# A change to a kernel

A Trainium2 kernel in Tile. Each change is traced through the code before it is run; then its result is given, and at the end why.

## The inputs

From the reference program:

~~~python
D_MODEL = 1024
BATCH = 1
SEQ = 128
DEPTH = 2
DEC_BATCH = 1
DEC_SEQ = 256
PAST_LEN = 128
GRID_W = 64
N_MIXERS = 2
N_ATTN_LAYERS = (DEPTH + 1) // 2
N_SSM_LAYERS = DEPTH // 2
N_MOD = 9
D_FF = 2816
MLA_HEADS = 16
Q_LORA = 512
KV_LORA = 256
QK_NOPE = 64
QK_ROPE = 32
V_HEAD = 64
QK_HEAD = QK_NOPE + QK_ROPE
MLA_IN = Q_LORA + KV_LORA + QK_ROPE
CACHE_DIM = KV_LORA + QK_ROPE
ROPE_BASE = 10000.0
Q_BLOCK = 128
SSM_EXPAND = 2
D_INNER = SSM_EXPAND * D_MODEL
SSM_HEADDIM = 64
SSM_HEADS = D_INNER // SSM_HEADDIM
SSM_GROUPS = 4
D_STATE = 128
CONV_W = 5
CONV_DIM = D_INNER + 2 * SSM_GROUPS * D_STATE
SSM_IN = D_INNER + CONV_DIM + 2 * SSM_HEADS
CHUNK = 128
EPS = 1e-6
kernel_name = 'hybrid_mla_ssd_prefix_diffusion_step'
~~~

The reference program's inputs, by name, type and shape:

~~~text
x_prompt: float32 [1, 128, 1024]
x_sample: float32 [1, 256, 1024]
cache_mla: float32 [1, 1, 128, 288]
state_ssm: float32 [1, 1, 2, 32, 64, 128]
c: float32 [1, 1024]
c_ctx: float32 [1024]
mod_w: float32 [2, 1024, 9216]
mod_b: float32 [2, 9216]
norm_g: float32 [2, 3, 1024]
ffn_w_in: float32 [2, 2, 1024, 5632]
ffn_w_out: float32 [2, 2, 2816, 1024]
mla_w_in: float32 [1, 1024, 800]
mla_q_norm: float32 [1, 512]
mla_kv_norm: float32 [1, 256]
mla_wq_b: float32 [1, 512, 1536]
mla_wkv_b: float32 [1, 256, 2048]
mla_wo: float32 [1, 1024, 1024]
ssm_w_in: float32 [1, 1024, 5184]
ssm_conv_w: float32 [1, 5, 3072]
ssm_conv_b: float32 [1, 3072]
ssm_dt_bias: float32 [1, 2, 32]
ssm_a_log: float32 [1, 2, 32]
ssm_d: float32 [1, 2, 32]
ssm_norm_g: float32 [1, 2048]
ssm_w_out: float32 [1, 2048, 1024]
final_norm_g: float32 [1024]
~~~

## The kernel

This version passes the check below.

~~~python
import math
from contextlib import ExitStack
import concourse.bass as bass
import concourse.tile as tile
from concourse import mybir
from concourse._compat import with_exitstack
F32 = mybir.dt.float32
F32R = mybir.dt.float32r
AF = mybir.ActivationFunctionType
ALU = mybir.AluOpType
AX = mybir.AxisListType
P = 128
D = 1024
KT = 8
NCTX = 128
NLAT = 256
NTOK = 384
NX = 386
DFF = 2816
NFF = 22
HEADS = 16
SHEADS = 32
NTAU = 16
EPS = 1e-6
ATT_SCALE = 1.0 / math.sqrt(96.0)
SEGS = ((0, 0, NCTX), (1, NCTX, NTOK))
UNIT = 8
HEAD = 3
FFN_UNITS = 66
N_UNITS = 4 * FFN_UNITS + 27 + 57
MOD_SECS = 18
_CST = {}
_off = 0
for _name, _n in (("modb", 144), ("norm_g", 48), ("final_g", 8), ("q_norm", 4), ("kv_norm", 2),
                  ("conv_w", 120), ("conv_b", 24), ("dt_bias", 1), ("a_log", 1), ("d0", 16), ("d1", 16),
                  ("ssm_g", 16), ("cc", 16)):
    _CST[_name] = (_off, _off + _n)
    _off += _n
N_CST = _off
_TAB = {}
_off = 0
for _name, _n in (("ident", 128), ("ones", 128), ("triu", 128), ("tril", 128), ("sup", 128), ("slo", 128)):
    _TAB[_name] = (_off, _off + _n)
    _off += _n
N_TAB = _off
@with_exitstack
def kernel_body(ctx, tc, xT_d, wstream, mod01, modw, crow_d, cst_d, tab_d, rope_d, ckvT_d, krT_d, h0_d,
                            y_d, cache_d, state_d, keys):
    nc = tc.nc
    mm = nc.tensor.matmul
    tt = nc.vector.tensor_tensor
    stt = nc.vector.scalar_tensor_tensor
    ts = nc.vector.tensor_scalar
    act = nc.scalar.activation
    pers = ctx.enter_context(tc.tile_pool(name="pers", bufs=1, reuse_waits="tile"))
    psum = ctx.enter_context(tc.tile_pool(name="psum", bufs=7, space=bass.MemoryType.PSUM))
    psmod = ctx.enter_context(tc.tile_pool(name="psmod", bufs=1, space=bass.MemoryType.PSUM))
    def bank(name):
        return psum.tile([P, 512], F32, tag="ps", name=name)
    cst = pers.tile([P, N_CST], F32, tag="cst", name="cst")
    tab = pers.tile([P, N_TAB], F32, tag="tab", name="tab")
    xT = pers.tile([P, KT, NTOK], F32, tag="xT", name="xT")
    xh = pers.tile([P, KT, NX], F32R, tag="xh", name="xh")
    xl = pers.tile([P, KT, NX], F32R, tag="xl", name="xl")
    mod = pers.tile([P, 144, 2], F32, tag="mod", name="mod")
    gs = pers.tile([P, KT, 2], F32, tag="gs", name="gs")
    hg = pers.tile([P, KT, 2], F32, tag="hg", name="hg")
    cst32 = pers.tile([P, KT, 32], F32, tag="cst32", name="cst32")
    acc = pers.tile([P, NTOK], F32, tag="acc", name="acc")
    rext = pers.tile([P, NX], F32, tag="rext", name="rext")
    dg = pers.tile([P, NTOK], F32, tag="dg", name="dg")
    def C(name, i=0, n=1):
        a = _CST[name][0] + i
        return cst[:, a:a + n]
    def T(name):
        a, b = _TAB[name]
        return tab[:, a:b]
    nc.sync.dma_start(cst, cst_d)
    nc.vector.memset(cst32, 0.0)
    nc.vector.memset(rext, 1.0)
    raws, his, los = {}, {}, {}
    pos = [0]
    def stream_dma(u):
        if u >= N_UNITS:
            return
        raws[u] = pers.tile([P, 1024], F32, tag="raw", name=f"raw{u}", bufs=4)
        nc.sync.dma_start(raws[u], wstream[u])
    def stream_split(u):
        if u >= N_UNITS:
            return
        his[u] = pers.tile([P, 1024], F32R, tag="whi", name=f"whi{u}", bufs=3)
        los[u] = pers.tile([P, 1024], F32R, tag="wlo", name=f"wlo{u}", bufs=3)
        nc.scalar.copy(his[u], raws[u])
        tt(out=los[u], in0=raws[u], in1=his[u], op=ALU.subtract)
        raws.pop(u)
        stream_dma(u + 4)
    def stream_used(u):
        his.pop(u)
        los.pop(u)
        stream_split(u + 3)
    def wmm(out, key, rh, rl, start, stop):
        u, c = divmod(pos[0], UNIT)
        pos[0] += 1
        keys.append(key)
        wh, wl = his[u][:, c * P:(c + 1) * P], los[u][:, c * P:(c + 1) * P]
        mm(out, wl, rh, start=start, stop=False)
        mm(out, wh, rl, start=False, stop=False)
        mm(out, wh, rh, start=False, stop=stop)
        if c == UNIT - 1:
            stream_used(u)
    def mod_round(r, pool):
        raw = pool.tile([P, KT, 512], F32, tag="mod01", name=f"mod01_{r}", bufs=4)
        for i in range(4):
            nc.sync.dma_start(raw[:, 2 * i:2 * i + 2, :], mod01[r][:, 2 * i:2 * i + 2, :])
        def run():
            ks = slice(2 * r, 2 * r + 2)
            ps = psmod.tile([P, 512], F32, tag="psmod", name=f"psmod_{r}")
            for kt in range(KT):
                g = kt % 4
                mm(ps[32 * g:32 * g + 32, :], cst32[:, kt, :], raw[:, kt, :], start=(kt < 4), stop=(kt >= 4),
                   tile_position=(0, 32 * g))
            sb = pool.tile([P, 512], F32, tag="modsb", name=f"modsb_{r}", bufs=2)
            nc.scalar.copy(sb, ps)
            yield
            pt = bank("modT")
            for q in range(4):
                nc.tensor.transpose(pt[:, q * P:(q + 1) * P], sb[:, q * P:(q + 1) * P], T("ident"))
            red = pool.tile([P, 4, 2], F32, tag="modred", name=f"modred_{r}", bufs=2)
            nc.vector.tensor_reduce(out=red, in_=pt.rearrange("p (b g z) -> p b z g", b=4, g=4)[:, :, 0:2, :],
                                    axis=AX.X, op=ALU.add)
            dst = mod[:, 0:2 * KT, :].rearrange("p (c k) s -> p c k s", c=2)
            mb = C("modb", 0, 2 * KT).rearrange("p (c k) -> p c k", c=2)
            for i in range(2):
                tt(out=dst[:, :, ks, i], in0=red[:, :, i].rearrange("p (c k) -> p c k", c=2), in1=mb[:, :, ks], op=ALU.add)
            prep_scale(0, 0, ks)
            prep_shift(0, 0, ks)
            for kt in (2 * r, 2 * r + 1):
                prep_x(kt)
            yield
        return run()
    silu_d = tc.dram_tile([2, 1024], F32, name="silu_d")
    def mod_steps(a, b, pool, junk):
        raw, steps = {}, []
        if a == b:
            return steps
        crow = pool.tile([P, 2, 1024], F32, tag="crow", name="crow")
        def load(n):
            if a + n < b:
                raw[n] = pool.tile([P, 1024], F32, tag="modraw", name=f"modraw{n}", bufs=2)
                nc.sync.dma_start(raw[n], modw[(a + n) // KT - 2, (a + n) % KT])
        def begin():
            for n in range(2):
                load(n)
            nc.gpsimd.dma_start(crow, silu_d.partition_broadcast(P))
        def step(n, s):
            j = a + n
            nc.vector.tensor_tensor_reduce(out=junk(), in0=raw[n], in1=crow[:, s, :], scale=1.0, scalar=C("modb", j),
                                           op0=ALU.mult, op1=ALU.add, accum_out=mod[:, j, s:s + 1])
            if s:
                raw.pop(n)
                load(n + 2)
        for n in range(b - a):
            for s in range(2):
                steps.append((1, lambda n=n, s=s: step(n, s)))
        steps.insert(0, (0, begin))
        return steps
    class Fill:
        def __init__(self, steps, slots, skip=0):
            self.steps, self.slots, self.at, self.done = list(steps), slots - skip, -skip, 0
            self.total = sum(w for w, _ in steps)
        def __call__(self, rest=False):
            self.at += 1
            upto = self.total * self.at / self.slots
            while self.steps and (rest or self.done + self.steps[0][0] <= upto + 1e-6):
                w, go = self.steps.pop(0)
                go()
                self.done += w
    def sec(layer, s):
        a = (layer * 9 + s) * KT
        return mod[:, a:a + KT, :]
    def rstd(sq, inv_n, out):
        ps = bank("rs")
        for c in range(3):
            mm(ps[:, c:c + 1], sq[:, c * P:(c + 1) * P], T("ones")[:, 0:1], start=True, stop=True)
        v, r, w = (pers.tile([P, 3], F32, tag=f"rs{i}", name=f"rs{i}", bufs=2) for i in range(3))
        ts(out=v, in0=ps[:, 0:3], scalar1=inv_n, scalar2=EPS, op0=ALU.mult, op1=ALU.add)
        act(r, v, AF.Sqrt)
        nc.vector.reciprocal(r, r)
        stt(out=w, in0=r, scalar=-0.5, op0=ALU.mult, in1=r, op1=ALU.mult)
        tt(out=w, in0=w, in1=v, op=ALU.mult)
        stt(out=r, in0=w, scalar=1.5, op0=ALU.add, in1=r, op1=ALU.mult)
        for c in range(3):
            ts(out=dg[:, c * P:(c + 1) * P], in0=T("ident"), scalar1=r[:, c:c + 1], scalar2=None, op0=ALU.mult)
        def spread():
            pb = bank("rb")
            mm(pb[:, :NTOK], T("ones"), dg, start=True, stop=True)
            nc.scalar.copy(out, pb[:, :NTOK])
        return spread
    def prep_scale(layer, sub, ks=slice(0, KT)):
        sc = sec(layer, 3 * sub + 1)
        g = C("norm_g", (layer * 3 + sub) * KT, KT)
        for s in range(2):
            stt(out=gs[:, ks, s], in0=sc[:, ks, s], scalar=1.0, op0=ALU.add, in1=g[:, ks], op1=ALU.mult)
    def prep_shift(layer, sub, ks=slice(0, KT)):
        sh = sec(layer, 3 * sub)[:, ks]
        nc.scalar.copy(xh[:, ks, NTOK:NX], sh)
        tt(out=xl[:, ks, NTOK:NX], in0=sh, in1=xh[:, ks, NTOK:NX], op=ALU.subtract)
    def prep_x(kt):
        for s, a, b in SEGS:
            act(xh[:, kt, a:b], xT[:, kt, a:b], AF.Copy, scale=gs[:, kt, s:s + 1])
        for s, a, b in SEGS:
            stt(out=xl[:, kt, a:b], in0=xT[:, kt, a:b], scalar=gs[:, kt, s:s + 1], op0=ALU.mult,
                in1=xh[:, kt, a:b], op1=ALU.subtract)
    def square(kt, first, room=None):
        if first:
            act(acc, xT[:, kt, :], AF.Square)
        else:
            sq = pers.tile([P, NTOK], F32, tag="sq", name=f"sq{kt}", bufs=2) if room is None else room
            act(sq, xT[:, kt, :], AF.Square)
            tt(out=acc, in0=acc, in1=sq, op=ALU.add)
    def norm_stat():
        return rstd(acc, 1.0 / D, rext[:, 0:NTOK])
    def in_first_pair(keyf, m0, m1):
        p0, p1 = bank("in0"), bank("in1")
        spread = None
        for m, ps in ((m0, p0), (m1, p1)):
            for k in range(KT - 1):
                wmm(ps[:, :NX], keyf(m, k), xh[:, k, :], xl[:, k, :], k == 0, False)
            if m == m0:
                spread = norm_stat()
        for m, ps in ((m0, p0), (m1, p1)):
            k = KT - 1
            wmm(ps[:, :NX], keyf(m, k), xh[:, k, :], xl[:, k, :], False, True)
        return p0, p1, spread
    def in_tile(keyf, m):
        ps = bank("in")
        for k in range(KT):
            wmm(ps[:, :NX], keyf(m, k), xh[:, k, :], xl[:, k, :], k == 0, k == KT - 1)
        return ps
    def residual(m, ps, gate, nxt, room=None):
        for s, a, b in SEGS:
            stt(out=xT[:, m, a:b], in0=ps[:, a:b], scalar=gate[:, m, s:s + 1], op0=ALU.mult,
                in1=xT[:, m, a:b], op1=ALU.add)
        if nxt != "final":
            prep_x(m)
        square(m, m == 0, room)
    def next_prep(nxt):
        if nxt != "final":
            prep_scale(*nxt)
            prep_shift(*nxt)
    def ffn_key(layer, which):
        return lambda m, k: ("fi", layer, which, m, k)
    def head_mm(keyf, tiles, k0):
        for m, ps in tiles:
            for k in (k0, k0 + 1):
                wmm(ps[:, :NX], keyf(m, k), xh[:, k, :], xl[:, k, :], k == 0, k == KT - 1)
    def ffn(layer, which, mods, nxt, head=None):
        sub = 0 if which == 0 else 2
        with tc.tile_pool(name=f"ffn{layer}{which}", bufs=1, reuse_waits="tile") as fp:
            ah = fp.tile([P, NFF, NTOK], F32R, tag="ah", name="ah")
            al = fp.tile([P, NFF, NTOK], F32R, tag="al", name="al")
            work = [None]
            steps = mod_steps(mods[0], mods[2], fp, lambda: work[0][:, 0:1024])
            cut = 2 * (mods[1] - mods[0]) + 1
            slots, skip = (2 * (NFF - HEAD) - 1, 2) if head is not None else (2 * NFF - 3, 4)
            fill_in, fill_out = Fill(steps[:cut], slots, skip), Fill(steps[cut:], 4 * KT - 3)
            keyf = ffn_key(layer, which)
            def evac(j, pg, pu):
                w = work[0] = fp.tile([P, 1024 + 2 * NX + NTOK], F32, tag="work", name=f"work{j}", bufs=2)
                g, u, sg = w[:, 1024:1024 + NX], w[:, 1024 + NX:1024 + 2 * NX], w[:, 1024 + 2 * NX:]
                tt(out=g, in0=pg[:, :NX], in1=rext, op=ALU.mult)
                tt(out=u, in0=pu[:, :NX], in1=rext, op=ALU.mult)
                for s, a, b in SEGS:
                    act(sg[:, a:b], g[:, a:b], AF.Silu, bias=g[:, NTOK + s:NTOK + s + 1])
                for s, a, b in SEGS:
                    stt(out=sg[:, a:b], in0=u[:, a:b], scalar=u[:, NTOK + s:NTOK + s + 1], op0=ALU.add,
                        in1=sg[:, a:b], op1=ALU.mult)
                nc.scalar.copy(ah[:, j, :], sg)
                nc.gpsimd.tensor_tensor(out=al[:, j, :], in0=sg, in1=ah[:, j, :], op=ALU.subtract)
            if head is not None:
                head_mm(keyf, head[0:2], KT - 2)
                spread = norm_stat()
                head_mm(keyf, head[2:], KT - 2)
                spread()
                for j in range(HEAD):
                    evac(j, head[2 * j][1], head[2 * j + 1][1])
                first = HEAD
            else:
                pg0, pu0, spread = in_first_pair(keyf, 0, NFF)
                first = 1
            for j in range(first, NFF):
                pg = in_tile(keyf, j)
                fill_in()
                if head is None and j == 1:
                    spread()
                pu = in_tile(keyf, NFF + j)
                if head is None and j == 1:
                    evac(0, pg0, pu0)
                evac(j, pg, pu)
                fill_in()
            fill_in(True)
            gate = sec(layer, 3 * sub + 2)
            ts(out=hg, in0=gate, scalar1=0.5, scalar2=None, op0=ALU.mult)
            next_prep(nxt)
            for m in range(KT):
                ps = bank("fo")
                work[0] = fp.tile([P, 1024 + 2 * NX + NTOK], F32, tag="work", name=f"workout{m}", bufs=2)
                for k in range(NFF):
                    wmm(ps[:, :NTOK], ("fo", layer, which, m, k), ah[:, k, :], al[:, k, :], k == 0, k == NFF - 1)
                    if k in (4, 9, 14, 19):
                        fill_out()
                residual(m, ps, hg, nxt, work[0][:, 1024:1024 + NTOK])
            fill_out(True)
    def mla(mods, nxt):
        layer = 0
        with ExitStack() as st:
            mp = st.enter_context(tc.tile_pool(name="mla", bufs=1, reuse_waits="tile"))
            def keyf(m, k):
                return ("mi", m, k)
            def mt(shape, tag, bufs, dt=F32):
                return mp.tile(shape, dt, tag=tag, name=tag, bufs=bufs)
            def et(shape, tag, bufs):
                return ep.tile(shape, F32, tag=tag, name=tag, bufs=bufs)
            def lt(shape, tag):
                return lp.tile(shape, F32, tag=tag, name=tag, bufs=2)
            ckvh, ckvl = mt([P, 2, 512], "ckvh", 1, F32R), mt([P, 2, 512], "ckvl", 1, F32R)
            qph, qpl = mt([P, 4, NTOK], "qph", 1, F32R), mt([P, 4, NTOK], "qpl", 1, F32R)
            oh, ol = mt([P, KT, NTOK], "oh", 1, F32R), mt([P, KT, NTOK], "ol", 1, F32R)
            kext = [mt([P, 512], f"kext{i}", 1) for i in range(4)]
            vt = mt([P, 4, 1024], "vt", 1)
            rq = mt([P, NTOK], "rqt", 1)
            early = st.enter_context(ExitStack())
            ep = early.enter_context(tc.tile_pool(name="mlaearly", bufs=1, reuse_waits="tile"))
            cck = et([P, 2, NCTX], "cck", 1)
            nc.gpsimd.dma_start(cck, ckvT_d)
            krot = et([P, NTOK], "krot", 1)
            nc.gpsimd.dma_start(rq, rope_d[:, 0])
            nc.gpsimd.dma_start(krot, rope_d[:, 1])
            for i in range(4):
                nc.gpsimd.dma_start(kext[i][64:128, 384:512], krT_d)
            def evac(ps):
                t = et([P, NX], "t", 2)
                tt(out=t, in0=ps[:, :NX], in1=rext, op=ALU.mult)
                return t
            def biased(out, t):
                for s, a, b in SEGS:
                    act(out[:, a:b], t[:, a:b], AF.Identity, bias=t[:, NTOK + s:NTOK + s + 1])
            *pk, spread = in_first_pair(keyf, 4, 5)
            pr = in_tile(keyf, 6)
            spread()
            pq0 = in_tile(keyf, 0)
            nc.scalar.copy(ckvh[:, :, 384:512], cck)
            tt(out=ckvl[:, :, 384:512], in0=cck, in1=ckvh[:, :, 384:512], op=ALU.subtract)
            kva = et([P, 2, NTOK], "kva", 1)
            kacc = et([P, NTOK], "kacc", 1)
            qacc = et([P, NTOK], "qacc", 1)
            kr = et([P, NTOK], "krt", 1)
            def square_into(total, x, first):
                if first:
                    act(total, x, AF.Square)
                else:
                    sq = pers.tile([P, NTOK], F32, tag="sq", name="sqm", bufs=2)
                    act(sq, x, AF.Square)
                    tt(out=total, in0=total, in1=sq, op=ALU.add)
            def q_a(i, ps):
                qa = et([P, NTOK], "qa", 2)
                biased(qa, evac(ps))
                square_into(qacc, qa, i == 0)
                act(qph[:, i, :], qa, AF.Copy, scale=C("q_norm", i))
                stt(out=qpl[:, i, :], in0=qa, scalar=C("q_norm", i), op0=ALU.mult, in1=qph[:, i, :],
                    op1=ALU.subtract)
            def q_mm(pq, h, ks):
                for k in ks:
                    wmm(pq[:, :NTOK], ("q", h, k), qph[:, k, :], qpl[:, k, :], k == 0, k == 3)
            def q_scale(ps):
                q = mt([P, NTOK], "qt", 4)
                tt(out=q, in0=ps[:, :NTOK], in1=rq, op=ALU.mult)
                return q
            for i in range(2):
                biased(kva[:, i, :], evac(pk[i]))
                square_into(kacc, kva[:, i, :], i == 0)
            biased(kr, evac(pr))
            q_a(0, pq0)
            for i in (1, 2):
                q_a(i, in_tile(keyf, i))
            spread = rstd(kacc, 1.0 / 256.0, kacc)
            q_a(3, in_tile(keyf, 3))
            pq = [bank("q"), bank("q")]
            for ks in (range(3), (3,)):
                for h in (0, 1):
                    q_mm(pq[h], h, ks)
            spread()
            for i in range(2):
                stt(out=kva[:, i, :], in0=kva[:, i, :], scalar=C("kv_norm", i), op0=ALU.mult, in1=kacc, op1=ALU.mult)
                nc.scalar.copy(ckvh[:, i, 0:NTOK], kva[:, i, :])
                tt(out=ckvl[:, i, 0:NTOK], in0=kva[:, i, :], in1=ckvh[:, i, 0:NTOK], op=ALU.subtract)
            spread = rstd(qacc, 1.0 / 512.0, qacc)
            nc.gpsimd.dma_start(cache_d[0:256, :].rearrange("(a p) t -> p a t", p=P), kva[:, :, 0:NCTX])
            nc.gpsimd.dma_start(cache_d[256:288, :], kr[0:32, 0:NCTX])
            tt(out=kr, in0=kr, in1=krot, op=ALU.mult)
            nc.vector.tensor_copy(krot[0:64, :], kr[64:128, :])
            tt(out=krot[64:128, :], in0=kr[0:64, :], in1=krot[0:64, :], op=ALU.add)
            for i in range(4):
                nc.gpsimd.tensor_copy(kext[i][64:128, 0:NTOK], krot[64:128, :])
            for h in (2, 3):
                pq.append(bank("q"))
                q_mm(pq[h], h, range(4))
            spread()
            tt(out=rq, in0=qacc, in1=rq, op=ALU.mult)
            for half in range(2):
                u = pos[0] // UNIT
                for c in range(UNIT):
                    keys.append(("v", half, c))
                pos[0] += UNIT
                for g in range(4):
                    ps = bank("v")
                    for k in range(2):
                        sh, sl = ckvh[:, k, g * P:(g + 1) * P], ckvl[:, k, g * P:(g + 1) * P]
                        wh, wl = his[u][:, k * 512:(k + 1) * 512], los[u][:, k * 512:(k + 1) * 512]
                        mm(ps, sh, wl, start=(k == 0), stop=False)
                        mm(ps, sl, wh, start=False, stop=False)
                        mm(ps, sh, wh, start=False, stop=(k == 1))
                    if g % 2:
                        nc.scalar.copy(vt[:, g, half * 512:(half + 1) * 512], ps)
                    else:
                        nc.vector.tensor_copy(vt[:, g, half * 512:(half + 1) * 512], ps)
                stream_used(u)
                if half == 0:
                    qs0 = [q_scale(pq[h]) for h in range(4)]
            def kq(p, qs):
                ps = bank("k")
                for k in range(2):
                    wmm(ps, ("k", p, k), ckvh[:, k, :], ckvl[:, k, :], k == 0, k == 1)
                kb = (2 * p) % 4
                nc.scalar.copy(kext[kb][0:64, :], ps[0:64, :])
                nc.scalar.copy(kext[kb + 1][0:64, :], ps[64:128, :])
                if qs is None:
                    qs = []
                    for h in (0, 1):
                        pqh = bank("q")
                        q_mm(pqh, 2 * p + h, range(4))
                        qs.append(q_scale(pqh))
                return qs
            def scores(h, q):
                kx = kext[h % 4]
                s0, s1 = bank("s0"), bank("s1")
                mm(s0[:, 0:384], q[:, 128:256], kx[:, 128:512], start=True, stop=True)
                mm(s0[:, 384:512], q[:, 0:128], kx[:, 0:128], start=True, stop=True)
                mm(s1[:, 0:384], q[:, 256:384], kx[:, 128:512], start=True, stop=True)
                parts = ((s0[:, 0:384], 0, 384), (s1[:, 0:384], 384, 768), (s0[:, 384:512], 768, 896))
                mx, sm = lt([P, 4], "mx"), lt([P, 4], "sm")
                pt = work[0] = lt([P, 896 + 1024], "p")
                for i, (s, a, b) in enumerate(parts):
                    nc.vector.tensor_reduce(out=mx[:, i:i + 1], in_=s, axis=AX.X, op=ALU.max)
                ts(out=mx[:, 0:3], in0=mx[:, 0:3], scalar1=-ATT_SCALE, scalar2=None, op0=ALU.mult)
                for i, (s, a, b) in enumerate(parts):
                    act(pt[:, a:b], s, AF.Exp, bias=mx[:, i:i + 1], scale=ATT_SCALE, accum_out=sm[:, i:i + 1])
                nc.vector.reciprocal(sm[:, 0:3], sm[:, 0:3])
                for i, (s, a, b) in enumerate(parts):
                    ts(out=pt[:, a:b], in0=pt[:, a:b], scalar1=sm[:, i:i + 1], scalar2=None, op0=ALU.mult)
                return pt
            def transposes(pt):
                ta, tb = bank("ta"), bank("tb")
                for kt in range(3):
                    for qi in range(2):
                        dst = ta[:, kt * 256 + qi * P:kt * 256 + (qi + 1) * P] if kt < 2 else tb[:, qi * P:(qi + 1) * P]
                        nc.tensor.transpose(dst, pt[:, qi * 384 + kt * P:qi * 384 + (kt + 1) * P], T("ident"))
                nc.tensor.transpose(tb[:, 256:384], pt[:, 768:896], T("ident"))
                pT = lt([P, 896], "pT")
                nc.scalar.copy(pT[:, 0:512], ta)
                nc.vector.tensor_copy(pT[:, 512:896], tb[:, 0:384])
                return pT
            def pv(p, pTs):
                ps = bank("pv")
                for i in range(4):
                    for h in range(2):
                        rows = ps[64 * h:64 * h + 64]
                        c = (2 * p + h) * 64
                        if i < 3:
                            mm(rows[:, 128:384], vt[:, i + 1, c:c + 64], pTs[h][:, 256 * i:256 * i + 256],
                               start=(i == 0), stop=(i == 2))
                        else:
                            mm(rows[:, 0:128], vt[:, 0, c:c + 64], pTs[h][:, 768:896], start=True, stop=True)
                nc.scalar.copy(oh[:, p, :], ps[:, 0:NTOK])
                tt(out=ol[:, p, :], in0=ps[:, 0:NTOK], in1=oh[:, p, :], op=ALU.subtract)
            early.close()
            lp = st.enter_context(tc.tile_pool(name="mlaloop", bufs=1, reuse_waits="tile"))
            work = [None]
            fill = Fill(mod_steps(mods[0], mods[1], lp, lambda: work[0][:, 896:]), HEADS // 2 - 1, 1)
            prev = None
            for p in range(HEADS // 2):
                qs = kq(p, qs0[2 * p:2 * p + 2] if p < 2 else None)
                new = []
                pTs = []
                for h in range(2):
                    if prev is not None:
                        pTs.append(transposes(prev[h]))
                    new.append(scores(2 * p + h, qs[h]))
                if prev is not None:
                    pv(p - 1, pTs)
                prev = new
                fill()
            fill(True)
            next_prep(nxt)
            gate = sec(layer, 5)
            pso = [bank(f"wo{m}") for m in range(4)]
            def wo(m, ks):
                for k in ks:
                    wmm(pso[m][:, :NTOK], ("o", m, k), oh[:, k, :], ol[:, k, :], k == 0, k == KT - 1)
            wo(0, range(7))
            pTs = [transposes(prev[h]) for h in range(2)]
            wo(1, range(7))
            pv(HEADS // 2 - 1, pTs)
            wo(2, range(7))
            wo(3, range(7))
            for m in range(4):
                wo(m, (7,))
                residual(m, pso[m], gate, nxt)
            for m in range(4, KT):
                pso.append(bank(f"wo{m}"))
                wo(m, range(KT))
                residual(m, pso[m], gate, nxt)
    def ssm(nxt):
        layer = 1
        outer = ExitStack()
        op_ = outer.enter_context(tc.tile_pool(name="ssmo", bufs=1, reuse_waits="tile"))
        inner = ExitStack()
        yz = op_.tile([P, NTAU, NTOK], F32, tag="yz", name="yz")
        yacc = op_.tile([P, NTOK], F32, tag="yacc", name="yacc")
        dsum = op_.tile([P, NTAU], F32, tag="dsum", name="dsum")
        sp = inner.enter_context(tc.tile_pool(name="ssmi", bufs=1, reuse_waits="tile"))
        cum_d = tc.dram_tile([64, NTOK], F32, name="cum_d")
        ecum_d = tc.dram_tile([64, NLAT], F32, name="ecum_d")
        def mt(shape, tag, bufs=1, dt=F32):
            return sp.tile(shape, dt, tag=tag, name=tag, bufs=bufs)
        def keyf(m, k):
            return ("si", m, k)
        MZ, MX, MB, MC, MDT = 0, 16, 32, 36, 40
        dtt = mt([P, NTOK], "dtt")
        e1, e2, e3 = mt([P, NTOK], "e1"), mt([P, NTOK], "e2"), mt([P, NTOK], "e3")
        ubuf = [mt([P, 390], f"u{i}") for i in range(2)]
        for u in ubuf:
            nc.gpsimd.memset(u, 0.0)
        tt(out=dsum, in0=C("d0", 0, 16), in1=C("d1", 0, 16), op=ALU.add)
        mcol = mt([P, 1], "mcol")
        nc.vector.memset(mcol, 1.0)
        act(mcol[64:128, :], C("a_log")[64:128, :], AF.Exp)
        ts(out=mcol[64:128, :], in0=mcol[64:128, :], scalar1=-1.0, scalar2=None, op0=ALU.mult)
        def evac(ps):
            t = mt([P, NX], "t", 2)
            tt(out=t, in0=ps[:, :NX], in1=rext, op=ALU.mult)
            return t
        nconv = [0]
        def conv(ps, ci, out):
            t = evac(ps)
            u = ubuf[nconv[0] % 2]
            nconv[0] += 1
            for s, a, b in SEGS:
                act(u[:, a + 2 + 2 * s:b + 2 + 2 * s], t[:, a:b], AF.Identity, bias=t[:, NTOK + s:NTOK + s + 1])
            ca = mt([P, NX], "ca", 2)
            act(ca, u[:, 0:NX], AF.Identity, bias=C("conv_b", ci), scale=C("conv_w", ci * 5))
            for k in range(1, 5):
                stt(out=ca, in0=u[:, k:k + NX], scalar=C("conv_w", ci * 5 + k), op0=ALU.mult, in1=ca, op1=ALU.add)
            act(out[:, 0:128], ca[:, 0:128], AF.Silu)
            act(out[:, 128:384], ca[:, 130:386], AF.Silu)
        pdt, pb, spread = in_first_pair(keyf, MDT, MB)
        pc0 = in_tile(keyf, MC)
        spread()
        px0 = in_tile(keyf, MX)
        t = evac(pdt)
        db = mt([P, 2], "db")
        ts(out=db, in0=t[:, NTOK:NX], scalar1=C("dt_bias"), scalar2=None, op0=ALU.add)
        for s, a, b in SEGS:
            ts(out=dtt[:, a:b], in0=t[:, a:b], scalar1=db[:, s:s + 1], scalar2=None, op0=ALU.add)
        stt(out=e1, in0=dtt, scalar=-1.0, op0=ALU.mult, in1=dtt, op1=ALU.max)
        act(e1, e1, AF.Exp, scale=-1.0)
        ts(out=e2, in0=e1, scalar1=1.0, scalar2=None, op0=ALU.add)
        act(e3, e2, AF.Ln)
        stt(out=e2, in0=e2, scalar=-1.0, op0=ALU.add, in1=e1, op1=ALU.subtract)
        ts(out=e1, in0=e1, scalar1=0.5, scalar2=-1.0, op0=ALU.mult, op1=ALU.add)
        tt(out=e2, in0=e2, in1=e1, op=ALU.mult)
        stt(out=dtt, in0=dtt, scalar=0.0, op0=ALU.max, in1=e2, op1=ALU.add)
        tt(out=dtt, in0=dtt, in1=e3, op=ALU.add)
        ts(out=dtt, in0=dtt, scalar1=mcol, scalar2=None, op0=ALU.mult)
        grp = {}
        def group_tiles(g, pbk=None, pck=None):
            bT, cT = mt([P, NTOK], "bT", 2), mt([P, NTOK], "cT", 2)
            conv(in_tile(keyf, MB + g) if pbk is None else pbk, 16 + g, bT)
            conv(in_tile(keyf, MC + g) if pck is None else pck, 20 + g, cT)
            grp[g] = [bT, cT]
        def group_post(g):
            bT, cT = grp[g]
            pt = bank("btok")
            for c in range(3):
                nc.tensor.transpose(pt[:, c * P:(c + 1) * P], bT[:, c * P:(c + 1) * P], T("ident"))
            btok = mt([P, NTOK], "btok", 2)
            nc.scalar.copy(btok, pt[:, 0:NTOK])
            pc = bank("cb")
            for c in range(3):
                mm(pc[:, c * P:(c + 1) * P], bT[:, c * P:(c + 1) * P], cT[:, c * P:(c + 1) * P], start=True, stop=True)
            cb = mt([P, 2, NTOK], "cb", 2)
            for d, name in ((0, "triu"), (1, "tril")):
                for c in range(3):
                    tt(out=cb[:, d, c * P:(c + 1) * P], in0=pc[:, c * P:(c + 1) * P], in1=T(name), op=ALU.mult)
            grp[g] = [bT, cT, btok, cb]
        dtok = mt([P, 3, P], "dtok")
        cumt = mt([P, 3, 64], "cumt")
        dcy = mt([P, 2, 3, 32], "dcy")
        ncum = mt([P, 3, 32], "ncum")
        def dt_post():
            pt = bank("dtT")
            for c in range(3):
                nc.tensor.transpose(pt[:, c * P:(c + 1) * P], dtt[:, c * P:(c + 1) * P], T("ident"))
            nc.vector.tensor_copy(dtok.rearrange("p a b -> p (a b)"), pt[:, 0:NTOK])
            pr = bank("cumr")
            for c in range(3):
                da = dtok[:, c, 64:128]
                mm(pr[0:32, c * P:(c + 1) * P], da[:, 0:32], T("triu"), start=True, stop=True)
                mm(pr[32:64, c * P:(c + 1) * P], da[:, 32:64], T("tril"), start=True, stop=True)
            cumr, ecumr = mt([64, NTOK], "cumr"), mt([64, NLAT], "ecumr")
            nc.vector.tensor_copy(cumr, pr[0:64, 0:NTOK])
            nc.sync.dma_start(cum_d, cumr)
            act(ecumr, pr[0:64, NCTX:NTOK], AF.Exp)
            nc.scalar.dma_start(ecum_d, ecumr)
            pc = bank("cum")
            for d, (incl, rest) in enumerate((("triu", "slo"), ("tril", "sup"))):
                cols = slice(64 + 32 * d, 96 + 32 * d)
                o = 192 + 96 * d
                for c in range(3):
                    mm(pc[:, c * 64 + 32 * d:c * 64 + 32 * d + 32], T(incl), dtok[:, c, cols], start=True, stop=True)
                mm(pc[:, o:o + 32], T(rest), dtok[:, 0, cols], start=True, stop=True)
                mm(pc[:, o + 32:o + 64], T(rest), dtok[:, 1 + d, cols], start=True, stop=True)
                mm(pc[:, o + 64:o + 96], T("ones"), dtok[:, 1 + d, cols], start=True, stop=True)
            nc.vector.tensor_copy(cumt.rearrange("p a b -> p (a b)"), pc[:, 0:192])
            act(dcy.rearrange("p a b c -> p (a b c)"), pc[:, 192:384], AF.Exp)
            for d in range(2):
                for ci, c in enumerate((0, 1 + d)):
                    tt(out=dcy[:, d, ci, :], in0=dcy[:, d, ci, :], in1=dtok[:, c, 32 * d:32 * d + 32], op=ALU.mult)
            ts(out=ncum, in0=cumt[:, :, 32:64], scalar1=-1.0, scalar2=None, op0=ALU.mult)
        xc, bc, h0, cp, xtk, xw, gm = {}, {}, {}, {}, {}, {}, {}
        def loads(*taus):
            for tau in taus:
                bc[tau] = mt([P, 2, 2, NTOK], "bc", 2)
                for d in range(2):
                    src = cum_d[d * 32 + 2 * tau:d * 32 + 2 * tau + 2, :]
                    nc.sync.dma_start(bc[tau][:, d], src.partition_broadcast(P))
            for tau in taus:
                cp[tau] = mt([P, 2, 2, NLAT], "cp", 2)
                for d in range(2):
                    src = ecum_d[d * 32 + 2 * tau:d * 32 + 2 * tau + 2, :]
                    nc.sync.dma_start(cp[tau][:, d], src.partition_broadcast(P))
                h0[tau] = mt([P, 2, P], "h0", 2)
                nc.sync.dma_start(h0[tau], h0_d[:, :, tau * P:(tau + 1) * P])
        def mwork(tau):
            b = bc[tau]
            g = tau // 4
            cT, cb = grp[g][1], grp[g][3]
            for d in range(2):
                for h in range(2):
                    nc.gpsimd.tensor_tensor(out=cp[tau][:, d, h, :], in0=cp[tau][:, d, h, :], in1=cT[:, NCTX:NTOK],
                                            op=ALU.mult)
            for h in range(2):
                i = 2 * tau + h
                for c in range(3):
                    sl = slice(c * P, (c + 1) * P)
                    act(b[:, 1, h, sl], b[:, 1, h, sl], AF.Identity, bias=ncum[:, c, i:i + 1])
                    stt(out=b[:, 0, h, sl], in0=b[:, 0, h, sl], scalar=cumt[:, c, i:i + 1], op0=ALU.subtract,
                        in1=b[:, 1, h, sl], op1=ALU.min)
            act(b[:, 0], b[:, 0], AF.Exp)
            for h in range(2):
                tt(out=gm[tau][:, h, :], in0=b[:, 0, h, :], in1=gm[tau][:, h, :], op=ALU.mult)
        def xtok(tau):
            pt = bank("xt")
            for c in range(3):
                nc.tensor.transpose(pt[:, c * P:(c + 1) * P], xc[tau][:, c * P:(c + 1) * P], T("ident"))
            xt = mt([P, 3, 2, 64], "xtk", 2)
            nc.scalar.copy(xt.rearrange("p a b c -> p (a b c)"), pt[:, 0:NTOK])
            w = mt([P, 2, 2, P], "xw", 2)
            for d in range(2):
                for ci, c in enumerate((0, 1 + d)):
                    nc.gpsimd.tensor_tensor(out=w[:, d, ci, :].rearrange("p (h q) -> p h q", h=2), in0=xt[:, c],
                                            in1=dcy[:, d, ci, 2 * tau:2 * tau + 2].unsqueeze(2).to_broadcast([P, 2, 64]), op=ALU.mult)
            xtk[tau], xw[tau] = xt, w
            cb = grp[tau // 4][3]
            gm[tau] = mt([P, 2, NTOK], "gm", 2)
            for h in range(2):
                i = 2 * tau + h
                nc.gpsimd.tensor_tensor(
                    out=gm[tau][:, h, :].rearrange("p (c i) -> p c i", c=3),
                    in0=cb[:, 0, :].rearrange("p (c i) -> p c i", c=3),
                    in1=dtok[:, :, i:i + 1].to_broadcast([P, 3, P]), op=ALU.mult)
                for c in range(3):
                    sl = slice(c * P, (c + 1) * P)
                    stt(out=gm[tau][:, h, sl], in0=cb[:, 1, sl], scalar=dtok[:, c, 32 + i:33 + i], op0=ALU.mult,
                        in1=gm[tau][:, h, sl], op1=ALU.add)
        def silu_z(pz):
            tz = evac(pz)
            zs = mt([P, NTOK], "zs", 3)
            for s, a, b in SEGS:
                act(zs[:, a:b], tz[:, a:b], AF.Silu, bias=tz[:, NTOK + s:NTOK + s + 1])
            return zs
        def ssd(tau, zs):
            g = tau // 4
            btok = grp[g][2]
            w, xt, h = xw[tau], xtk[tau], h0[tau]
            pst = bank("st")
            for d in range(2):
                for ci, c in enumerate((0, 1 + d)):
                    mm(pst[:, (ci * 2 + d) * P:(ci * 2 + d + 1) * P], btok[:, c * P:(c + 1) * P], w[:, d, ci, :],
                       start=True, stop=True)
            sto = mt([P, 2, P], "sto", 2)
            nc.scalar.copy(sto.rearrange("p a b -> p (a b)"), pst[:, 0:256])
            nc.sync.dma_start(state_d[:, :, tau * P:(tau + 1) * P], sto)
            h1 = mt([P, 2, P], "h1", 2)
            for d in range(2):
                for hh in range(2):
                    i = 2 * tau + hh
                    stt(out=h1[:, d, hh * 64:hh * 64 + 64], in0=h[:, d, hh * 64:hh * 64 + 64],
                        scalar=dcy[:, d, 2, i:i + 1], op0=ALU.mult,
                        in1=pst[:, 256 + d * P + hh * 64:256 + d * P + hh * 64 + 64], op1=ALU.add)
            py = bank("y")
            for c in range(3):
                for hh in range(2):
                    mm(py[64 * hh:64 * hh + 64, c * P:(c + 1) * P], xt[:, c, hh, :], gm[tau][:, hh, c * P:(c + 1) * P],
                       start=(c == 0), stop=False)
            for hs, last in ((h, False), (h1, True)):
                for d in range(2):
                    c = 1 + d if hs is h else 2 - d
                    for hh in range(2):
                        mm(py[64 * hh:64 * hh + 64, c * P:(c + 1) * P], hs[:, d, hh * 64:hh * 64 + 64],
                           cp[tau][:, d, hh, (c - 1) * P:c * P], start=False, stop=(last and d == 1))
            y = mt([P, NTOK], "y", 2)
            stt(out=y, in0=xc[tau], scalar=dsum[:, tau:tau + 1], op0=ALU.mult, in1=py[:, 0:NTOK], op1=ALU.add)
            nc.gpsimd.tensor_tensor(out=yz[:, tau, :], in0=y, in1=zs, op=ALU.mult)
        group_tiles(0, pb, pc0)
        for s in range(NTAU + 2):
            if s >= 2:
                mwork(s - 2)
            if s < NTAU:
                if s % 4 == 0 and s > 0:
                    group_tiles(s // 4)
                xc[s] = mt([P, NTOK], "xc", 4)
                conv(in_tile(keyf, MX + s) if s else px0, s, xc[s])
                if s == 1:
                    z_first = [silu_z(in_tile(keyf, MZ + i)) for i in range(2)]
                    with tc.high_priority(60):
                        dt_post()
                    loads(0, 1)
            if s >= 2:
                zs = z_first[s - 2] if s < 5 else silu_z(in_tile(keyf, MZ + s - 2))
            if 1 <= s <= NTAU:
                if (s - 1) % 4 == 0:
                    group_post((s - 1) // 4)
                xtok(s - 1)
            if s == 2:
                z_first.append(silu_z(in_tile(keyf, MZ + 2)))
            if s >= 2:
                ssd(s - 2, zs)
            if 2 <= s < NTAU:
                loads(s)
        inner.close()
        next_prep(nxt)
        gate = sec(layer, 5)
        yp = outer.enter_context(tc.tile_pool(name="ssmy", bufs=1, reuse_waits="tile"))
        yh, yl = [], []
        for k in range(NTAU):
            yh.append(yp.tile([P, NTOK], F32R, tag=f"yh{k}", name=f"yh{k}"))
            yl.append(yp.tile([P, NTOK], F32R, tag=f"yl{k}", name=f"yl{k}"))
            act(yh[k], yz[:, k, :], AF.Copy, scale=C("ssm_g", k))
            stt(out=yl[k], in0=yz[:, k, :], scalar=C("ssm_g", k), op0=ALU.mult, in1=yh[k], op1=ALU.subtract)
        for k in range(NTAU):
            if k == 0:
                act(yacc, yz[:, k, :], AF.Square)
            else:
                sq = yp.tile([P, NTOK], F32, tag="sqy", name="sqy", bufs=2)
                act(sq, yz[:, k, :], AF.Square)
                nc.gpsimd.tensor_tensor(out=yacc, in0=yacc, in1=sq, op=ALU.add)
        def so(ps, m, ks):
            for k in ks:
                wmm(ps[:, :NTOK], ("so", m, k), yh[k], yl[k], k == 0, k == NTAU - 1)
        def fin(m, ps):
            t = yp.tile([P, NTOK], F32, tag="t", name="tso", bufs=2)
            tt(out=t, in0=ps[:, :NTOK], in1=rext[:, :NTOK], op=ALU.mult)
            residual(m, t, gate, nxt)
        pso = [bank(f"so{m}") for m in range(4)]
        for m in range(4):
            so(pso[m], m, range(14))
            if m == 2:
                spread = rstd(yacc, 1.0 / 2048.0, rext[:, 0:NTOK])
        spread()
        for m in range(4):
            so(pso[m], m, (14, 15))
            fin(m, pso[m])
        for m in range(4, KT):
            ps = bank(f"so{m}")
            so(ps, m, range(NTAU))
            fin(m, ps)
        outer.close()
    with tc.tile_pool(name="start", bufs=1, reuse_waits="tile") as sp0:
        def load_x(r):
            nc.sync.dma_start(xT[:, 2 * r:2 * r + 2, :], xT_d[:, 2 * r:2 * r + 2, :])
        runs = [mod_round(0, sp0)]
        nc.sync.dma_start(tab[:, 0:256], tab_d[:, 0:256])
        stream_dma(0)
        load_x(0)
        stream_dma(1)
        runs.append(mod_round(1, sp0))
        load_x(1)
        stream_dma(2)
        stream_dma(3)
        runs.append(mod_round(2, sp0))
        load_x(2)
        crow = sp0.tile([2, 1024], F32, tag="crow2", name="crow2")
        nc.gpsimd.dma_start(crow, crow_d)
        act(cst32[:, :, 0:2], C("cc", 0, 16).rearrange("p (k s) -> p k s", s=2), AF.Silu)
        head = [(m + j, bank("in")) for j in range(HEAD) for m in (0, NFF)]
        key0 = ffn_key(0, 0)
        next(runs[0])
        act(crow, crow, AF.Silu)
        nc.gpsimd.dma_start(silu_d, crow)
        next(runs[0])
        stream_split(0)
        runs.append(mod_round(3, sp0))
        load_x(3)
        for u in (1, 2):
            stream_split(u)
        for r in (1, 2, 3):
            next(runs[r])
            head_mm(key0, head[:1], 2 * r - 2)
            next(runs[r])
            head_mm(key0, head[1:], 2 * r - 2)
            for kt in ((2 * r - 2, 2 * r - 1) if r < 3 else (4, 5, 6, 7)):
                square(kt, kt == 0)
    ffn(0, 0, (16, 40, 56), (0, 1), head)
    mla((56, 64), (0, 2))
    nc.gpsimd.dma_start(tab[:, 256:N_TAB], tab_d[:, 256:N_TAB])
    ffn(0, 1, (64, 88, 104), (1, 0))
    ffn(1, 0, (104, 128, 144), (1, 1))
    ssm((1, 2))
    ffn(1, 1, (144, 144, 144), "final")
    assert pos[0] == N_UNITS * UNIT, (pos[0], N_UNITS * UNIT)
    rstd(acc, 1.0 / D, rext[:, 0:NTOK])()
    for kt in range(KT):
        act(xT[:, kt, :], xT[:, kt, :], AF.Copy, scale=C("final_g", kt))
        eng = nc.gpsimd if kt in (1, 4, 6) else nc.vector
        eng.tensor_tensor(out=xT[:, kt, :], in0=xT[:, kt, :], in1=rext[:, 0:NTOK], op=ALU.mult)
        (nc.sync if kt % 2 else nc.scalar).dma_start(y_d[kt], xT[:, kt, :])
def _weights(inputs, keys):
    import numpy as np
    fi, fo = np.asarray(inputs["ffn_w_in"]), np.asarray(inputs["ffn_w_out"])
    mi, wq = np.asarray(inputs["mla_w_in"])[0], np.asarray(inputs["mla_wq_b"])[0]
    wkv, wo = np.asarray(inputs["mla_wkv_b"])[0], np.asarray(inputs["mla_wo"])[0]
    si, so = np.asarray(inputs["ssm_w_in"])[0], np.asarray(inputs["ssm_w_out"])[0]
    swap = [i ^ 8 for i in range(32)]
    kr = [768 + i for i in range(32)] * 2 + [768 + i for i in swap] * 2
    out = np.empty((N_UNITS, P, 1024), np.float32)
    out[...] = 0
    def rows(k):
        return slice(k * P, (k + 1) * P)
    for t, key in enumerate(keys):
        u, c = divmod(t, UNIT)
        kind = key[0]
        if kind == "fi":
            _, l, i, m, k = key
            src = fi[l, i, rows(k), rows(m)]
        elif kind == "fo":
            _, l, i, m, k = key
            src = fo[l, i, rows(k), rows(m)]
        elif kind == "mi":
            _, m, k = key
            src = mi[rows(k), rows(m)] if m < 6 else mi[rows(k)][:, kr]
        elif kind == "v":
            _, half, cc = key
            k, q = divmod(cc, 4)
            h = half * 8 + q * 2
            src = np.concatenate([wkv[rows(k), j * 128 + 64:j * 128 + 128] for j in (h, h + 1)], axis=1)
        elif kind == "k":
            _, p, k = key
            src = np.concatenate([wkv[rows(k), j * 128:j * 128 + 64] for j in (2 * p, 2 * p + 1)], axis=1)
        elif kind == "q":
            _, h, k = key
            cols = [h * 96 + i for i in range(96)] + [h * 96 + 64 + i for i in swap]
            src = wq[rows(k)][:, cols]
        elif kind == "o":
            _, m, k = key
            src = wo[rows(k), rows(m)]
        elif kind == "si":
            _, m, k = key
            src = si[rows(k), rows(m)] if m < 40 else np.concatenate([si[rows(k), 5120:5184]] * 2, axis=1)
        else:
            _, m, k = key
            src = so[rows(k), rows(m)]
        out[u, :, c * P:(c + 1) * P] = src
    return out
def _tables():
    import numpy as np
    tab = np.zeros((P, N_TAB), np.float32)
    i = np.arange(P)
    tab[:, 0:128] = np.eye(P)
    tab[:, 128:256] = 1.0
    tab[:, 256:384] = i[:, None] <= i[None, :]
    tab[:, 384:512] = i[:, None] >= i[None, :]
    tab[:, 512:640] = i[:, None] < i[None, :]
    tab[:, 640:768] = i[:, None] > i[None, :]
    t = np.arange(NLAT)
    freqs = (1.0 / (np.float32(10000.0) ** (np.arange(0, 16, 2, dtype=np.float32) / np.float32(16)))).astype(np.float32)
    cos, sin = np.ones((32, NTOK), np.float32), np.zeros((32, NTOK), np.float32)
    for j in range(32):
        ax, half, f = j // 16, (j // 8) % 2, j % 8
        pos = (t // 64 if ax == 0 else t % 64).astype(np.float32)
        ang = pos * freqs[f]
        cos[j, NCTX:] = np.cos(ang)
        sin[j, NCTX:] = np.sin(ang) if half else -np.sin(ang)
    rope = np.zeros((P, 2, NTOK), np.float32)
    rq, kr = rope[:, 0], rope[:, 1]
    rq[0:64] = 1.0
    rq[64:96] = cos
    rq[96:128] = sin
    kr[0:32] = kr[32:64] = cos
    kr[64:96] = kr[96:128] = sin
    return tab, rope
def _constants(a):
    import numpy as np
    def cols(v):
        return np.asarray(v).reshape(-1, P).T
    cw = np.asarray(a["ssm_conv_w"])[0].reshape(5, 24, P).transpose(2, 1, 0).reshape(P, 120)
    dtb = np.asarray(a["ssm_dt_bias"])[0].reshape(64)
    alog = np.asarray(a["ssm_a_log"])[0].reshape(64)
    d = np.asarray(a["ssm_d"])[0]
    cc = np.stack([cols(a["c_ctx"]), cols(a["c"])], axis=2).reshape(P, 16)
    parts = [cols(a["mod_b"]), cols(a["norm_g"]), cols(a["final_norm_g"]), cols(a["mla_q_norm"]), cols(a["mla_kv_norm"]),
             cw, cols(a["ssm_conv_b"]), np.concatenate([dtb, dtb])[:, None], np.concatenate([alog, alog])[:, None],
             cols(np.repeat(d[0], 64)), cols(np.repeat(d[1], 64)), cols(a["ssm_norm_g"]), cc]
    return np.concatenate(parts, axis=1)
_OUTS = [((8, 128, 384), "float32"), ((288, 128), "float32"), ((128, 2, 2048), "float32")]
def kernel(**inputs):
    import numpy as np
    import concourse.bacc as _bacc
    from concourse.bass_utils import run_bass_kernel_spmd as _run
    a = {k: np.asarray(v) for k, v in inputs.items()}
    x = np.concatenate([a["x_prompt"][0], a["x_sample"][0]], axis=0)
    cache = a["cache_mla"][0, 0]
    mw = np.concatenate([a["mod_w"][0], a["mod_w"][1]], axis=1)
    host = {
        "xT": x.T.reshape(KT, P, NTOK).transpose(1, 0, 2),
        "w": None,
        "mod01": mw[:, 0:2048].reshape(KT, P, 2, 4, 256).transpose(3, 1, 0, 2, 4).reshape(4, P, KT, 512),
        "modw": mw.T.reshape(MOD_SECS, KT, P, 1024)[2:],
        "crow": np.stack([a["c_ctx"].reshape(D), a["c"].reshape(D)]),
        "cst": _constants(a),
        "tab": _tables()[0],
        "rope": _tables()[1],
        "ckvT": cache[:, :256].T.reshape(2, P, NCTX).transpose(1, 0, 2),
        "krT": np.concatenate([cache[:, 256:].T] * 2, axis=0),
        "h0": a["state_ssm"][0, 0].transpose(3, 0, 1, 2).reshape(P, 2, 2048),
    }
    nc = _bacc.Bacc("TRN2", target_bir_lowering=False, num_devices=1)
    args = []
    for name, v in host.items():
        shape = (N_UNITS, P, 1024) if v is None else v.shape
        args.append(nc.dram_tensor(f"in_{name}_dram", shape, F32, kind="ExternalInput").ap())
    for i, (shape, _) in enumerate(_OUTS):
        args.append(nc.dram_tensor(f"out_{i}_dram", shape, F32, kind="ExternalOutput").ap())
    keys = []
    with tile.TileContext(nc) as tc:
        kernel_body(tc, *args, keys)
    host["w"] = _weights(a, keys)
    arrays = {f"in_{name}_dram": np.ascontiguousarray(v) for name, v in host.items()}
    r = _run(nc, [arrays], core_ids=[0])
    y, cache_o, state_o = (np.asarray(r.results[0][f"out_{i}_dram"]) for i in range(3))
    y = np.ascontiguousarray(y.reshape(D, NTOK).T)
    return (
        np.ascontiguousarray(y[:NCTX])[None],
        np.ascontiguousarray(y[NCTX:])[None],
        np.ascontiguousarray(cache_o.T)[None, None],
        np.ascontiguousarray(state_o.reshape(P, 2, SHEADS, 64).transpose(1, 2, 3, 0))[None, None],
    )
~~~

## The check

Each version is built for the chip and then run in the instruction-level simulator with its race detector on. The run must end, and the outputs must be finite and agree with the reference within bounds. A version can fail by a data race, a semaphore race, a deadlock, NaN or inf, wrong values, a read of memory that it has not written, or a refusal by the build. The simulator fills memory that was never written with NaN and refuses most reads of bytes that still belong to an earlier tile. Tile gives a tile its slot at its first write; tiles of one tag take their slots in the order in which the code first writes them, while other ready work may be reordered; a deadlock over slots is found when the kernel is built.

## Change 1, to the kernel above

~~~diff
--- before.py
+++ after.py
@@ -832,10 +832,10 @@
             for kt in ((2 * r - 2, 2 * r - 1) if r < 3 else (4, 5, 6, 7)):
                 square(kt, kt == 0)
     ffn(0, 0, (16, 40, 56), (0, 1), head)
-    mla((56, 64), (0, 2))
+    mla((56, 62), (0, 2))
     nc.gpsimd.dma_start(tab[:, 256:N_TAB], tab_d[:, 256:N_TAB])
-    ffn(0, 1, (64, 88, 104), (1, 0))
-    ffn(1, 0, (104, 128, 144), (1, 1))
+    ffn(0, 1, (62, 86, 102), (1, 0))
+    ffn(1, 0, (102, 128, 144), (1, 1))
     ssm((1, 2))
     ffn(1, 1, (144, 144, 144), "final")
     assert pos[0] == N_UNITS * UNIT, (pos[0], N_UNITS * UNIT)
~~~

### Trace

1. Hunks. There is one hunk with three altered calls.
   - `mla((56, 64), …)` becomes `mla((56, 62), …)`. It touches the `mod` columns filled in the attention loop, tags `modraw` and `crow`, and the `Fill` counts.
   - `ffn(0, 1, (64, 88, 104), …)` becomes `(62, 86, 102)`. It touches `mod` columns, `steps`, `cut`, and the `work` junk area.
   - `ffn(1, 0, (104, 128, 144), …)` becomes `(102, 128, 144)`. It touches the same things. No shapes, pool tags, PSUM banks or semaphores are named.

2. Coverage as a whole. The column ranges after the change are 0–15 from `mod_round`, 16–55 from `ffn(0, 0)`, 56–61 from `mla`, 62–101 from `ffn(0, 1)`, and 102–143 from `ffn(1, 0)`. Every one of the 144 columns is written exactly once. The union is unbroken, so the remaining question is timing.

3. Indices. `modw[(a + n) // KT - 2, (a + n) % KT]` for column 62 gives 62 // 8 - 2 = 5 and 62 % 8 = 6. For column 102 it gives 12 - 2 = 10 and 6. The tensor has 16 sections of 8, so both are in bounds, and `C("modb", j)` follows the same j. Indexing closes on this line.

4. Step counts.
   - In `mla`, b - a = 6 gives 12 weighted steps and one `begin` of weight 0. `Fill(…, HEADS // 2 - 1, 1)` has slots 6, and `fill(True)` drains what is left.
   - `load` is guarded by `if a + n < b`. The first trip loads n = 0 and 1; step (0, s=1) pops raw 0 and loads n = 2. A middle trip at n = 3 loads n = 5. The last trip at n = 5 asks for n = 7, where 63 < 62 is false.
   - In `ffn(0, 1)`, `cut = 2 * (mods[1] - mods[0]) + 1` = 49. That is `begin` plus 48 steps, so columns 62–85 go to `fill_in` and 86–101 to `fill_out`.
   - In `ffn(1, 0)`, `cut` = 53, so columns 102–127 go to `fill_in` and 128–143 to `fill_out`.
   - The `modraw` rotation over two slots is unchanged in form, each slot released by the s = 1 step. No slot cycle arises.

5. Who reads `mod` after `mla`'s fill? The code runs `fill(True)`, then `next_prep(nxt)` with nxt = (0, 2).
   - `prep_scale(0, 2)` takes `sec(layer, 3 * sub + 1)` = section 7. `a = (layer * 9 + s) * KT` = 56, so it is `mod[:, 56:64, :]`.
   - `prep_shift(0, 2)` takes section 6, columns 48–55, which `ffn(0, 0)` wrote through its `fill_out(True)`.
   - Are columns 62 and 63 written by then? `mla` stops at 61. The only later writer is `accum_out=mod[:, j, s:s + 1]` in `ffn(0, 1)`, whose `fill_in` runs after `mla` has returned.
   - The read is `stt(out=gs[:, ks, s], in0=sc[:, ks, s], …)` with ks = 0..7, so it covers both missing columns for s = 0 and s = 1.

6. Could scheduling save it? The read is traced before the write, so dependency tracking makes the later write a write-after-read successor. The order is therefore fixed against the kernel. Could the bytes hold something else? `mod` is a `bufs=1` tile of `pers` with no memset (only `cst32` and `rext` get one), and `mod_round` writes just columns 0–15. So columns 62 and 63 are unwritten at the read, on every schedule.

7. Consequence. If the read were let through, `gs[:, 6:8, :]` would take the NaN fill. `prep_x(6)` and `prep_x(7)` scale `xT` by it into `xh` and `xl`, and every product of `ffn(0, 1)` contracts over k = 6, 7. The fault would then reach the outputs as well.

8. The other boundaries.
   - In `ffn(0, 1)`, `next_prep((1, 0))` follows `fill_in(True)`. It reads section 9 (72–79) and section 10 (80–87). Columns 86–87 come only in `fill_out`, so this is a second fault of the same kind.
   - Its gate, section 8 (64–71), is written in time.
   - In `ffn(1, 0)`, the gate is section 11 (88–95), and `next_prep((1, 1))` reads 96–111. Columns 96–101 come from `ffn(0, 1)` and 102–111 from `fill_in`, so both close.
   - `ssm` reads section 14 (112–119), then 120–135, and the last `ffn` reads 136–143. All are written by the end of `ffn(1, 0)`.

9. Weighing. Two certain reads precede their writers: columns 62–63 at the end of `mla`, met first, then 86–87 in `ffn(0, 1)`. No race, deadlock or build rule is involved, because the read is ordered, only too early. NaN would be the symptom and the unwritten read its cause. The forecast is that the version fails by reading `mod` memory that was never written, with NaN in the outputs as the less likely first report.

Verdict before the run: it reads memory that it has not written, or goes out of bounds (chance of passing: 2 in 100).

### Result

The version read memory that it had not written, or went out of bounds.

~~~text
RuntimeError: Attempt to read data for sbuf tensor mod_69 (id: 11) accessed memory that's partially uninitialized
~~~

## Trying a fix

Step 5 found it: `mod_69` is the tile `mod`, and the first early read takes columns 62–63 of 56–63 in `prep_scale(0, 2)`. Step 8 adds columns 86–87. Columns 56–57 move back to `ffn(0, 0)`, so `mla` keeps six columns; the next cut returns to 88.

~~~diff
--- before.py
+++ after.py
@@ -832,8 +832,8 @@
             for kt in ((2 * r - 2, 2 * r - 1) if r < 3 else (4, 5, 6, 7)):
                 square(kt, kt == 0)
-    ffn(0, 0, (16, 40, 56), (0, 1), head)
-    mla((56, 62), (0, 2))
+    ffn(0, 0, (16, 40, 58), (0, 1), head)
+    mla((58, 64), (0, 2))
     nc.gpsimd.dma_start(tab[:, 256:N_TAB], tab_d[:, 256:N_TAB])
-    ffn(0, 1, (62, 86, 102), (1, 0))
+    ffn(0, 1, (64, 88, 102), (1, 0))
     ffn(1, 0, (102, 128, 144), (1, 1))
     ssm((1, 2))
~~~

Columns 16–57, 58–63, 64–101 and 102–143 still cover the rest once. Sections 7 and 10 now end at 64 and 88, before their `next_prep` reads. In `ffn(0, 0)` the `fill_out` steps rise from 32 to 36 over 29 slots, sometimes two per call, as `fill_in` already does. No tile grows, so space is unchanged. The small risk left is an ordering effect of the shifted steps. Chance of passing: 95 in 100.

The patched version passed the check.

The pass bears out both cuts together, and the patch cures the fault with no added order; it was not run on a chip. The patch keeps six columns in `mla` and all of the third altered call, but gives up the cut at 86 and loads `ffn(0, 0)` instead. By the code, going back to `mla((56, 64), …)` would also fill section 7 in time, but it would take back that part of the change (not run). "now end at 64 and 88" is loose about sections, fixed by `a = (layer * 9 + s) * KT`: the fills now end there.

## Why change 1 failed

The rule comes from the code and the message: a column must be written before a read that covers it, and `next_prep` reads whole sections. Before the change, `mla` filled the whole of its section before `next_prep(nxt)`, and the cut at 88 did the same in `ffn(0, 1)`.

A chip would be harmed too (not run): `gs[:, 6:8, :]` would come from whatever those bytes held, scaling `prep_x(6)` and `prep_x(7)` wrongly.

The trace in hindsight. The forecast was right, by the real cause. Steps 5 and 6 decided it, and both hold. Recounted, the figures hold: 12 weighted steps and 6 slots in `mla`, cuts 49 and 53, section reads 72–87 and 96–111.

The result settles the doubt whether the unwritten read is refused before NaN shows in an output: it is. The second fault of step 8 was never shown by a run of its own; by the code it was real, and the patched version does not have it, since its `fill_in` covers 64 to 87. No step rested on left-out lines.

To carry over. When a range of work spread over phases is moved to a new boundary, full coverage is not enough: for each phase, compare the last column filled by the end of its `fill(True)` or `fill_in(True)` with the whole section that `next_prep` and the gate then read.
